# A change to a kernel

A Trainium2 kernel in raw Bass. Each change is traced through the code before it is run; then its result is given, and at the end why.

## The inputs

From the reference program:

~~~python
D_MODEL = 1024
BATCH = 1
SEQ = 512
DEPTH = 2
CHUNK = 64
HEAD_DIM = 64
GROUP_WIDTH = D_MODEL // 4
N_HEADS = GROUP_WIDTH // HEAD_DIM
ROPE_THETA = 10000.0
NEG_INF = -1e30
A_PREV_CHUNKS = 8
REL_CLIP = 128
MLA_NOPE_DIM = HEAD_DIM
MLA_ROPE_DIM = HEAD_DIM // 2
MLA_V_DIM = HEAD_DIM
MLA_Q_RANK = 192
MLA_KV_RANK = 128
Q_BLOCK = 128
SWA_WINDOW = 128
SWA_PREV_CHUNKS = SWA_WINDOW // CHUNK
SWA_KV_HEADS = 2
MEM_LEN = 256
MEM_HEADS = 4
SPLIT_WIDTHS = (
    GROUP_WIDTH, GROUP_WIDTH, GROUP_WIDTH, GROUP_WIDTH,
    MLA_Q_RANK, MLA_KV_RANK, MLA_ROPE_DIM, GROUP_WIDTH,
    GROUP_WIDTH, SWA_KV_HEADS * HEAD_DIM, SWA_KV_HEADS * HEAD_DIM, GROUP_WIDTH,
    GROUP_WIDTH, GROUP_WIDTH,
)
PROJ_WIDTH = sum(SPLIT_WIDTHS)
MIX_WIDTH = D_MODEL
FOURIER_WIDTH = MIX_WIDTH // 2
N_HEADS_2 = (MIX_WIDTH - FOURIER_WIDTH) // HEAD_DIM
N_KV_HEADS = 2
KV_GROUP = N_HEADS_2 // N_KV_HEADS
WINDOW = 128
BLOCK = 128
D_FF = 2816
CONV_WIDTH = 3
EPS = 1e-6
def setup_inputs(seed=0):
    out = dict(first_inputs(seed))
    for name, value in second_inputs(seed + 1).items():
        if name != "x":
            out[name + "_2"] = value
    return out
def setup_inputs(seed=0):
    import zlib
    import numpy as np
    out = dict(_drawn_inputs(seed))
    spreads = {}
    factors = {'rel_bias': 5.623,
     'mla_q_norm': 8.0,
     'w_uq': 2.736,
     'mla_kv_norm': 8.0,
     'swa_sinks': 8.0,
     'norm1_2': 3.302,
     'b_fourier_2': 3.193,
     'q_norm_2': 7.105,
     'k_norm_2': 7.786,
     'sink_2': 8.0,
     'g_fourier_out_2': 6.106,
     'g_attn_out_2': 5.27,
     'norm2_2': 5.481,
     'conv_b_2': 5.363}
    for name, (base, spread) in spreads.items():
        noise = np.random.default_rng([zlib.crc32(name.encode()), seed]).standard_normal(out[name].shape)
        drawn = base * np.exp(spread * noise) if base else spread * noise
        out[name] = __import__('jax').numpy.asarray(drawn.astype(out[name].dtype))
    for name, factor in factors.items():
        out[name] = (out[name] * factor).astype(out[name].dtype)
    return out
~~~

## The kernel

This version passes the check below. Parts that the changes do not touch are left out, as marked.

~~~python
from contextlib import ExitStack
import numpy as np
import concourse.bass as bass
from concourse import mybir
ALU = mybir.AluOpType
ACT = mybir.ActivationFunctionType
AX = mybir.AxisListType
F32 = mybir.dt.float32
F32R = mybir.dt.float32r
I32 = mybir.dt.int32
P = 128
DEPTH = 2
TOK = 512
DM = 1024
KD = DM // P
TT = TOK // P
HD = 64
MEM = 256
FT = 22
HALVES = ((0, 12), (12, 10))
BIAS_ROW = 640
SEQF = 258
SLOT = 2 * 2 * 516
PITCH = SLOT + 48
LINES = 256
W_PHASE = 192
FOLDED = 256
SIN_COLS, EDGE_ROW = 2 * SEQF, 2 * SEQF + 2 * FOLDED
FOLD_COLS = 2 * TOK
UP_WIDTH = 2 * KD * P
HALF_SLOT = KD * P
ALPHA = (2.0 * DEPTH) ** 0.25
NEG = -1e30
RING = 4
PIECES = 8
SCALE_B = float((HD + HD // 2) ** -0.5)
B1_CHUNKS = 19
B2_FIRST, B2_CHUNKS = DEPTH * B1_CHUNKS, 12 + 12 + 8 + 10 + 8
def mem_chunk(l, half):
    return 2 * half + 1 if l == 0 else l * B1_CHUNKS + half
def b1_chunk(l, k):
    return 2 * k if l == 0 and k < 2 else l * B1_CHUNKS + 2 + k
def b2_chunk(l, k):
    return B2_FIRST + l * B2_CHUNKS + k
def segments():
    marks = [(0, True, 2), (b1_chunk(0, AHEAD // 2), True, PIECES), (b1_chunk(1, 0), True, 1),
             (b1_chunk(1, AHEAD // 2), True, PIECES), (b2_chunk(0, 0), True, PIECES), (b2_chunk(0, 2), True, PIECES),
             (b2_chunk(0, 7), "fold", PIECES), (b2_chunk(0, 8), True, PIECES), (b2_chunk(0, 12), None, 0)]
    segs = [(c, end - c, SLOT, "mixed", c, by_act, pieces) for (c, by_act, pieces), (end, _, _) in zip(marks, marks[1:])]
    for l in range(DEPTH):
        if l:
            row = b2_chunk(0, 12) + 12 * (l - 1)
            segs.append((b2_chunk(l, 0), 2, SLOT, "mixed", row, True, 1))
            segs.append((b2_chunk(l, 2), 5, SLOT, "mixed", row + 2, True, PIECES))
            segs.append((b2_chunk(l, 7), 1, SLOT, "mixed", row + 7, "fold", PIECES))
            segs.append((b2_chunk(l, 8), 4, SLOT, "mixed", row + 8, True, PIECES))
        c = b2_chunk(l, 12)
        for n, (f0, nf) in enumerate(HALVES):
            early = 2 if n == 0 else 0
            if early:
                segs.append((c, early, UP_WIDTH, "up", l * FT, True, PIECES))
            segs.append((c + early, nf - early, UP_WIDTH, "up", l * FT + f0 + early, True, 1))
            segs.append((c + nf, KD, nf * P, f"down{n}", l * KD, True, 1))
            c += nf + KD
    return segs
W_IN_TILES = ["aq0", "aq1", "ak0", "ak1", "av0", "av1", "ag0", "ag1", "mq0", "mq1", "mg0", "mg1",
              "bkv", "bq0", "bq1", "ck", "cq0", "cq1", "cv", None, None, None, "cg0", "cg1", "bg0", "bg1"]
AHEAD = 12
CHUNK_CQ, CHUNK_CV, CHUNK_U, CHUNK_CG, CHUNK_BG = 8, 9, 10, 11, 12
OUT_ORDER = [0, 1, 6, 7, 4, 5, 2, 3]
def fourier_units(l):
    units = []
    for n in range(2, 2 * TT):
        units += [[], [("u", l, n % TT, n // TT)]]
    units += [[], [("A", l, 1, 0)]] + [[("A", l, cs, i)] for cs, i in ((0, 0), (1, 1), (0, 1))]
    units += [[("pq", l, n)] for n in range(5)]
    for o in range(4):
        units += [[("yP", l, o)], [("yQ", l, o)]]
    units += [[("y_ms", l)]]
    return units
def b1_units(l):
    units = []
    for t in ("bkv", "bq0", "bq1", "ck"):
        units += [[], [], [], [("w", l, t)]]
    units += [[("lat_ms", l)]] + [[], [], [], [("w", l, "cq0")]]
    units += [[("lat_q", l), ("lat_kv", l)]] + [[], [], [], [("w", l, "cq1")]] + [[], [], [], [("w", l, "cv")]]
    units += [[("uk", l, 0), ("uk", l, 1)], [("uk", l, 2), ("uk", l, 3)], [("tv", l, "cv")]]
    for name in ("uv", "uq"):
        units += [[(name, l, 0), (name, l, 1)], [(name, l, 2), (name, l, 3)]]
    units += [[]]
    for t in ("cg0", "cg1"):
        units += [[], [], [], [("w", l, t)]]
    for t in ("bg0", "bg1"):
# ... lines 94 to 101 stand in the diff
        for name in names:
            b = banks[at[0] % len(banks)]
            take_on(b, name)
            at[0] += 1
    def take_on(b, name):
        plan[name] = (places[0], b, uses[b])
        places[0] += 1
        uses[b] += 1
    def pair_bank(it):
        return (2, 4)[it["n"] // 2 % 2] + it["par"]
    def interleave(pairs, units, block):
        n, left = 0, list(units)
        for t in range(len(pairs) + 2):
            if t < len(pairs):
                for it in pairs[t]:
                    plan[("S", it["n"])] = (None, pair_bank(it), uses[pair_bank(it)])
            if t >= 2 and pairs[t - 2][0]["last"]:
                take_on(n % 2, ("bc", pairs[t - 2][0]["o"]))
                n += 1
            if 1 <= t <= len(pairs):
                for it in pairs[t - 1]:
                    take_on(pair_bank(it), ("T", it["n"]))
            for _ in range(units_in_step(block, pairs, t)):
                for name in left.pop(0) if left else []:
                    take_on(n % 2, name)
                    n += 1
        assert not left
    for l in range(DEPTH):
        for s in range(2):
            take(*[("w", l, t) for t in W_IN_TILES[2 * s:2 * s + 2]])
            if l == 0:
                take(*[(("mk", "mv")[s], l, t) for t in range(2)])
        take(*[("w", l, t) for t in W_IN_TILES[4:AHEAD]], )
        for b in range(2):
            take_on(4 + b, ("tv", l, f"av{b}"))
        at[0] += 2
        interleave(pairs_block1(l), b1_units(l), 1)
        take(*[("wout", l, t) for t in range(KD)])
        ahead = l + 1 < DEPTH
        take(*[("mk", l + 1, 0)] * ahead, ("mean_bc", l), *[("mk", l + 1, 1), ("mv", l + 1, 0)] * ahead, ("var", l), ("ln_bc", l),
             *[("mv", l + 1, 1)] * ahead)
    for l in range(DEPTH):
        take(("q", l, 0), ("q", l, 1))
        take_on(4, ("ms", 2 * l))
        if l == 0:
            take(("q", l, 2))
        take_on(5, ("inv_bc", 2 * l))
        if l:
            take(("q", l, 2))
        take(("q", l, 3), ("k", l), ("v", l))
        for b, name in ((2 + l, ("hms", l)), (0, ("u", l, 0, 0)), (3 - l, ("tv2", l)), (5, ("hmt", l)), (1, ("u", l, 1, 0)), (4, ("k_bc", l))):
            take_on(b, name)
        interleave(pairs_block2(l), fourier_units(l), 2)
        for b, name in ((2, ("yf_bc", l)), (3, ("ya_ms", l)), (4, ("ya_bc", l))):
            take_on(b, name)
        for t in range(KD):
            take_on((0, 1, 3, 2)[t % 4], ("wo", l, t))
        for h, (f0, nf) in enumerate(HALVES):
            for f in range(f0, f0 + nf):
                take(("gate", l, f))
                if f == 1:
                    take_on(5, ("inv_bc", 2 * l + 1))
                take(("val", l, f))
                if f == 0:
                    take_on(4, ("ms", 2 * l + 1))
            take(*[("down", l, h, t) for t in range(KD)])
    return plan
def vector_columns():
    cols, at = {}, 0
    def add(name, n):
        nonlocal at
        cols[name] = (at, n)
        at += n
    for name in ("invf64", "invf32", "eps5", "eps6", "eps6x64"):
        add(name, 1)
    for l in range(DEPTH):
        for name, n in (("gq", 2), ("gkv", 1), ("lng", KD), ("lnb", KD), ("sinkc", 4)):
            add((name, l), n)
        for name, n in (("g1", KD), ("bf", 4), ("qn", 1), ("kn", 1), ("sink2", 8), ("gf", 4),
                        ("ga", 4), ("g2", KD)):
            add((name, l), n)
# ... lines 183 to 188 stand in the diff
    k0 = max(0, qt - 1) if branch in "CW" else 0
    last = min(TT - 1, qt + 1) if branch == "W" else qt
    return k0, last + 1 - k0
def steps_of(branch, groups, n, o):
    out = []
    for pair, heads, tile in groups:
        for qts in STEPS[branch]:
            step = [dict(branch=branch, pair=pair, par=par, tile=tile, sink=branch in "CW", n=n + par, o=o, h=heads[par], subs=[],
                         first=qts == STEPS[branch][0], last=qts == STEPS[branch][-1]) for par in range(2)]
            off = 0
            for qt in qts:
                k0, nb = keys_of(branch, qt)
                for it in step:
                    it["subs"].append(dict(qt=qt, k0=k0, nb=nb, off=off))
                off += nb * P
            for it in step:
                it["width"] = off
            out.append(step)
            n += 2
        o += 1
    return out
def pairs_block1(l):
    out = []
    for b, branch in enumerate("AMCB"):
        groups = [(pair, [pair + 2 * par if branch == "C" else 2 * pair + par for par in range(2)], 2 * "ABCM".index(branch) + pair)
                  for pair in range(2)]
        out += steps_of(branch, groups, 2 * (B1_STEPS * l + len(out)), 8 * l + 2 * b)
    return out
def pairs_block2(l):
    groups = [(t, [t, t + 4], t) for t in range(4)]
    return steps_of("W", groups, 2 * (DEPTH * B1_STEPS + B2_STEPS * l), 8 * DEPTH + 4 * l)
def build(nc, dram, out):
    ring = ring_plan()
    vec_cols, n_vec = vector_columns()
    ctx = ExitStack()
    with ctx:
        base = -(-nc.sbuf_base // 64) * 64
        at = [base]
        def place(name, shape, dt, offset=None, phase=None):
            size = int(np.prod(shape[1:])) * 4
            if phase is not None:
                at[0] += (phase - at[0]) % LINES
            where = at[0] if offset is None else offset
            if offset is None:
                at[0] += -(-size // 32) * 32
            return nc.alloc_sbuf_tensor_at(name, shape, dt, offset=where)
        w_hi = place("w_hi", [P, 2, PITCH], F32R, phase=W_PHASE)
        pad = at[0] - 4 * (PITCH + PITCH - SLOT)
        w_stage = place("w_stage", [P, 2, SLOT], F32, at[0] - 4 * (PITCH - SLOT))
        at[0] += 4 * (2 * SLOT - (PITCH - SLOT))
        w_lo = place("w_lo", [P, 2, PITCH], F32R, phase=W_PHASE)
        at[0] -= 4 * (PITCH - SLOT)
        xt = place("xt", [P, KD, TOK], F32)
        xh = place("xh", [P, KD, TOK], F32R, phase=0)
        xl = place("xl", [P, KD, TOK], F32R)
        g = place("g", [P, KD, TOK], F32)
        probs = place("probs", [P, 3, TOK], F32)
        probs_t = place("probs_t", [P, 2, TOK], F32)
        tmp = place("tmp", [P, 4, TOK], F32)
        pos_i = place("pos_i", [P, TOK], I32, at[0] - 4 * TOK * 4)
        ident = place("ident", [P, P], F32)
        ones = place("ones", [P, 1], F32)
        masks = place("masks", [P, 8, P], F32)
        bias_r = place("bias_r", [P, 4, TOK], F32)
        cos64 = place("cos64", [P, TOK], F32)
        sin64 = place("sin64", [P, TOK], F32)
        cos32 = place("cos32", [P, TOK], F32)
        sin32 = place("sin32", [P, TOK], F32)
        vec = place("vec", [P, n_vec], F32)
        convw = place("convw", [P, DEPTH, FT, 8], F32)
        neg_max = place("neg_max", [P, 2, 8], F32, pad)
        row_sum = place("row_sum", [P, 2, 8], F32, pad + 64)
        row_inv = place("row_inv", [P, 2, 8], F32, pad + 128)
        sink_exp = place("sink_exp", [P, 8], F32)
        neg_sink = place("neg_sink", [P, DEPTH, 12], F32)
        stat = place("stat", [P, 8], F32)
        rtok = place("rtok", [P, 8], F32)
        one_row = place("one_row", [P, 2], F32)
        at[0] += -at[0] % LINES
        union = at[0]
# ... lines 269 to 367 left out
        block = ctx.enter_context(nc.Block())
# ... lines 369 to 386 left out
        @block.sync
# ... lines 388 to 437 left out
        @block.gpsimd
# ... lines 439 to 475 left out
        @block.tensor
        def _(pe):
# ... lines 478 to 518 left out
            def attention(pairs, l, block, between):
                N = len(pairs)
                for t in range(N + 2):
                    if t < N:
# ... lines 523 to 525 left out
                        for n in range(len(it["subs"])):
                            for it in pairs[t]:
                                sub, o = it["subs"][n], acquire(("S", it["n"])) if n == 0 else bank(("S", it["n"]))
                                ins = nc.tensor.matmul(o[:, sub["off"]:sub["off"] + sub["nb"] * P], q_of(it, sub), k_of(it, sub),
                                                       start=True, stop=True, skip_group_check=True)
                                if n == len(it["subs"]) - 1:
                                    ins.then_inc(S("scores_ready"), 1)
                    if t >= 2:
# ... lines 534 to 543 left out
                        for n, sub in enumerate(it["subs"]):
                            cols = slice(sub["qt"] * P, sub["qt"] * P + P)
                            for j in range(sub["nb"]):
                                for it in pair:
# ... lines 548 to 550 left out
                                    if n == len(it["subs"]) - 1 and j == sub["nb"] - 1:
# ... lines 552 to 559 left out
                    for _ in range(units_in_step(block, pairs, t)):
# ... lines 561 to 930 left out
        @block.scalar
        def _(act):
# ... lines 933 to 976 left out
            def attention(pairs, l, block, take_sums, after_out, between):
                N = len(pairs)
                for t in range(N + 4):
                    if t >= 1:
                        for _ in range(units_in_step(block, pairs, t - 1)):
# ... lines 982 to 986 left out
                    if t < N:
                        for it in pairs[t]:
# ... lines 989 to 992 left out
                            for sub in it["subs"]:
# ... lines 994 to 1011 left out
            for l in range(DEPTH):
# ... lines 1013 to 1032 left out
                    act.wait_ge(S("vec_loaded"), 16)
                    act.wait_ge(S("const_loaded"), 16 * 4)
                    rotary_tables()
                for t in range(2):
                    evac(w(f"ag{t}"), g[:, t, :], ACT.Silu)
                round_chunk(b1_chunk(l, 3) + 2)
                for t in range(2):
                    evac(w(f"mq{t}"), qm[:, t, :], scale=0.125)
                round_chunk(b1_chunk(l, 4) + 2)
                for t in range(2):
                    evac(w(f"mg{t}"), g[:, 6 + t, :], ACT.Silu)
                def token_major(name, dst):
                    wait_full(act, name)
                    A(dst, bank(name)[:, :].rearrange("p (j c) -> p j c", j=TT), ACT.Copy).then_inc(freed(name), 1)
                for t in range(2):
                    token_major(("tv", l, f"av{t}"), va[:, :, t * P:t * P + P])
                def later_projections():
                    slot = [0]
                    def until(n):
                        while slot[0] < n:
                            slot[0] += 1
                            yield
                    def round_halves(n, c):
                        for half in range(2):
                            yield from until(n + half)
                            round_chunk(c, half=half)
                    for n, k, name, rows, sq_rows in ((3, 2, "bkv", P, P), (7, 0, "bq0", P, P), (11, 1, "bq1", 96, 64)):
                        if name != "bq0":
                            yield from round_halves(n - 3, b1_chunk(l, 7 if name == "bkv" else 8))
                        yield from until(n)
                        wait_full(act, w(name))
                        chain.step(A(raw[0:rows, k, :], bank(w(name))[0:rows, :], ACT.Copy))
                        A(tmp[0:sq_rows, k, :], bank(w(name))[0:sq_rows, :], ACT.Square).then_inc(freed(w(name)), 1)
                    yield from until(15)
                    evac(w("ck"), kc[:, :])
                    yield from until(16)
                    round_chunk(b1_chunk(l, 9), half=0)
                    wait_full(act, ("lat_ms", l))
                    chain.step(A(stat[:, 0:4], bank(("lat_ms", l))[:, 0:4], ACT.Sqrt, bias=V("eps6"), scale=1024.0 / 192))
                    evac(("lat_ms", l), stat[:, 4:8], ACT.Sqrt, cols=slice(4, 8), bias=V("eps6"), scale=1024.0 / 128)
                    yield from until(17)
                    round_chunk(b1_chunk(l, 9), half=1)
                    yield from until(20)
                    evac(w("cq0"), qc[:, 0, :], scale=0.125)
                    yield from until(24)
                    act.wait_ge(S("pv_done"), 2 * (B1_STEPS * l + 2 * len(STEPS["A"])))
                    for k, (j, rows) in enumerate(((0, P), (1, 64), (2, P))):
                        act.wait_ge(S("lat_normed"), 3 * l + k + 1)
                        A(lat_h[0:rows, j, :], raw[0:rows, j, :], ACT.Copy).then_inc(S("lat_hi"), 1)
                    yield from until(25)
                    evac(w("cq1"), qc[:, 1, :], scale=0.125)
                    yield from until(26)
                    round_chunk(b1_chunk(l, 10), half=0)
                    yield from until(27)
                    round_chunk(b1_chunk(l, 10), half=1)
                    yield from until(29)
                    evac(w("cv"), qb[:, 2, :])
                    for n in range(2):
                        yield from until(30 + n)
                        round_chunk(b1_chunk(l, 11), half=n)
                        for h in (2 * n, 2 * n + 1):
                            evac(("uk", l, h), kb[0:64, h, :], rows=slice(0, 64))
                    yield from until(32)
                    token_major(("tv", l, "cv"), vc[:, :, :])
                    for n in range(2):
                        yield from until(33 + n)
                        for t in (2 * n, 2 * n + 1):
                            evac(("uv", l, t), vb[:, t, :], cols=slice(0, 256))
                    for n in range(2):
                        yield from until(35 + n)
                        for h in (2 * n, 2 * n + 1):
                            evac(("uq", l, h), qb[0:96, h, :], rows=slice(0, 96), scale=SCALE_B)
                    yield from round_halves(38, b1_chunk(l, 12))
                    yield from until(41)
                    evac(w("cg0"), g[:, 4, :])
                    yield from until(45)
                    evac(w("cg1"), g[:, 5, :], ACT.Silu)
                    wait_taken(act, w("cg0"))
                    A(g[:, 4, :], g[:, 4, :], ACT.Silu).then_inc(S("gates_ready"), 1)
                    yield from round_halves(46, b1_chunk(l, 13))
# ... lines 1113 to 1119 stand in the diff
                ahead = l + 1 < DEPTH
                if ahead:
                    load(mem_f[:, :, :], dram["mem"], "mem_loaded")
                    load_bias(l + 1)
                round_chunk(b1_chunk(l, 14))
                round_chunk(b1_chunk(l, 15))
                if ahead:
                    split_memory(l + 1)
                round_chunk(b1_chunk(l, 16))
                if ahead:
                    for half in range(2):
                        round_chunk(mem_chunk(l + 1, half))
                    take_memory(l + 1, 0, 0)
                else:
                    act.wait_ge(S("rope_done"), 11 * DEPTH)
                    load(cos64[:, :], dram["cos_w"], "tables_loaded")
                    load(sin64[:, :], dram["sin_w"], "tables_loaded")
                    load(head_ones[:, :], dram["head_ones"], "tables_loaded")
                if not ahead:
                    for n in range(2):
                        round_chunk(b2_chunk(0, n))
                for k in range(KD):
                    act.wait_ge(S("centred"), KD * l + k + 1)
                    A(g[:, k, :], xt[:, k, :], ACT.Square).then_inc(S("centred_sq"), 1)
                if ahead:
                    take_memory(l + 1, 0, 1)
                    round_chunk(b1_chunk(l + 1, 0))
                    take_memory(l + 1, 1, 0)
                evac(("var", l), stat[:, 4:8], ACT.Sqrt, cols=slice(0, 4), bias=V("eps5"))
                for k in range(KD):
                    act.wait_ge(S("ln_scaled"), KD * l + k + 1)
                    chain.step(A(xt[:, k, :], xt[:, k, :], ACT.Identity, bias=V(("lnb", l), k)))
                    if l + 1 < DEPTH:
                        A(xh[:, k, :], xt[:, k, :], ACT.Copy).then_inc(S("x_hi"), 1)
                    else:
                        A(xh[:, k, :], xt[:, k, :], ACT.Copy, scale=V(("g1", 0), k)).then_inc(S("x_hi"), 1)
                if ahead:
                    take_memory(l + 1, 1, 1)
                    round_chunk(b1_chunk(l + 1, 1))
                else:
                    for k in range(KD):
                        A(g[:, k, :], xt[:, k, :], ACT.Square).then_inc(S("norm_sq"), 1)
            for l in range(DEPTH):
                def norm_std(name, n=4, scale=1.0):
                    wait_full(act, name)
                    A(stat[:, 0:n], bank(name)[:, 0:n], ACT.Sqrt, bias=V("eps6"), scale=scale).then_inc(freed(name), 1)
                norm_std(("ms", 2 * l))
                for t in range(5):
                    name = ("q", l, t) if t < 4 else ("k", l)
                    wait_full(act, name)
                    A(head_sq(t), bank(name)[:, :], ACT.Square).then_inc(S("head_sq"), 1)
                    if t in (1, 3):
                        round_chunk(b2_chunk(l, 2 + t // 2))
                evac(("hms", l), probs[:, 0, :])
                act.wait_ge(S("head_ms"), l + 1)
                chain.step(A(head_inv[:, 0:4, :, :], head_inv[:, 0:4, :, :], ACT.Sqrt, bias=V("eps6x64"), scale=64.0))
                A(head_inv[:, 4, :, :], head_inv[:, 4, :, :], ACT.Sqrt, bias=V("eps6")).then_inc(S("head_std"), 1)
                name = ("tv2", l)
                wait_full(act, name)
                A(v2[:, :, :], bank(name)[:, :].rearrange("p (j c) -> p j c", j=TT), ACT.Copy).then_inc(freed(name), 1)
                def u_side(n):
                    name = ("u", l, n % TT, n // TT)
                    wait_full(act, name)
                    A(eo[:, n % 2, 0, :], bank(name)[:, P:2 * P], ACT.Copy, scale=rtok[:, n % TT:n % TT + 1]).then_inc(S("u_side"), 1)
                def parts(tile, n):
                    return tile[:, n % TT, :].rearrange("p (s c) -> p s c", s=2)[:, :, n // TT * P:n // TT * P + P]
                def u_hi(n):
                    wait_taken(act, ("u", l, n % TT, n // TT))
                    A(parts(u_h, n), eo[:, n % 2, 1:3, :], ACT.Copy).then_inc(S("u_hi"), 1)
                for n in range(2):
                    u_side(n)
                round_chunk(b2_chunk(l, 4))
                def fourier():
                    for n in range(2, 2 * TT):
                        if n == 2:
                            u_hi(0)
                        if n in (4, 5):
                            round_chunk(b2_chunk(l, 5), half=n - 4)
                        yield
                        u_hi(n - 1)
# ... lines 1200 to 1310 left out
        @block.vector
        def _(dve):
# ... lines 1313 to 1370 left out
            def attention(pairs, l, block, finish, between, scale_gate=None):
                N = len(pairs)
                for t in range(N + 5):
                    if t >= 1:
                        for _ in range(units_in_step(block, pairs, t - 1)):
                            next(between, None)
                    if t < N:
                        for it in pairs[t]:
                            dve.wait_ge(S("scores_ready"), it["n"] + 1)
                            for sub in it["subs"]:
# ... lines 1381 to 1418 left out
                                              scalar=neg_sink[:, l, 4 + h:5 + h], op0=ALU.add, op1=ALU.min, accum_out=top)
            sinks = [0]
            def row_sums(pair):
                it = pair[1]
                sums = row_sum[:, it["o"] % 2, :]
                dve.wait_ge(S("exp_done"), it["n"] + 1)
                if it["sink"]:
                    sinks[0] += 2
                    dve.wait_ge(S("sink_exp"), sinks[0])
                    step(v.tensor_tensor(sums, sums, sink_exp[:, :], ALU.add))
                v.reciprocal(row_inv[:, it["o"] % 2, :], sums).then_inc(S("inv_ready"), 1)
            def out_lo(l, n):
                k = OUT_ORDER[n]
                dve.wait_ge(S("mix_hi"), 8 * l + n + 1)
                v.tensor_tensor(xl[:, k, :], g[:, k, :], xh[:, k, :].bitcast(F32), ALU.subtract).then_inc(S("mix_split"), 1)
            def square_sum(n, k):
                dve.wait_ge(S("norm_sq"), KD * n + k + 1)
                if k >= 2:
                    dve.wait_ge(S("sq_sum"), (KD - 1) * n + k - 1)
                v.tensor_tensor(g[:, 0, :], g[:, 0, :], g[:, k, :], ALU.add).then_inc(S("sq_sum"), 1)
            x_stage = [1]
            def x_lo(k, gain=None):
                dve.wait_ge(S("x_hi"), KD * x_stage[0] + k + 1)
                if gain is None:
                    ins = v.tensor_tensor(xl[:, k, :], xt[:, k, :], xh[:, k, :].bitcast(F32), ALU.subtract)
                else:
                    ins = v.scalar_tensor_tensor(out=xl[:, k, :], in0=xt[:, k, :], scalar=V(gain, k), in1=xh[:, k, :].bitcast(F32),
                                                 op0=ALU.mult, op1=ALU.subtract)
                ins.then_inc(S("x_split"), 1)
                if k == KD - 1:
                    x_stage[0] += 1
            for l in range(DEPTH):
                dve.wait_ge(S("bias_loaded"), 16 * (l + 1))
                for h in range(4):
                    step(v.tensor_tensor(bias_r[:, h, P - 1::-1], bias_r[:, h, P - 1::-1], masks[:, 1, :], ALU.add))
                full = slice(0, P)
                rr = slice(64, 96)
                def later_projections():
                    slot = [0]
                    def until(n):
                        while slot[0] < n:
                            slot[0] += 1
                            yield
                    yield from until(16)
                    wait_taken(dve, ("lat_ms", l))
                    v.reciprocal(rtok[:, :], stat[:, :]).then_inc(S("lat_inv"), 1)
                    yield from until(21)
                    name = ("lat_q", l)
                    wait_full(dve, name)
                    v.scalar_tensor_tensor(out=raw[:, 0, :], in0=raw[:, 0, :], scalar=V(("gq", l)), in1=bank(name)[:, :],
                                           op0=ALU.mult, op1=ALU.mult).then_inc(S("lat_normed"), 1)
                    v.scalar_tensor_tensor(out=raw[0:64, 1, :], in0=raw[0:64, 1, :], scalar=V(("gq", l), 1, 1, slice(0, 64)),
                                           in1=bank(name)[0:64, :], op0=ALU.mult, op1=ALU.mult).then_inc(S("lat_normed"), 1)
                    dve.wait_ge(S("lat_normed"), 3 * l + 2)
                    dve.sem_inc(freed(name), 1)
                    name = ("lat_kv", l)
                    wait_full(dve, name)
                    v.scalar_tensor_tensor(out=raw[:, 2, :], in0=raw[:, 2, :], scalar=V(("gkv", l)), in1=bank(name)[:, :],
                                           op0=ALU.mult, op1=ALU.mult).then_inc(S("lat_normed"), 1)
                    dve.wait_ge(S("lat_normed"), 3 * l + 3)
                    dve.sem_inc(freed(name), 1)
                    yield from until(22)
                    dve.wait_ge(S("ck_swapped"), 64 * (l + 1))
                    rope(tmp[:, 3, :], kc[:, :], full, cos64, sin64, [kc[:, :]], "rope_done")
                    dve.wait_ge(S("kr_swapped"), 32 * (l + 1))
                    rope(tmp[rr, 2, :], raw[rr, 1, :], rr, cos32, sin32, [kb[rr, h, :] for h in range(4)], "rope_done")
                    yield from until(25)
                    dve.wait_ge(S("pv_done"), 2 * (B1_STEPS * l + 2 * len(STEPS["A"])))
                    for k, (j, rows) in enumerate(((0, P), (1, 64), (2, P))):
                        dve.wait_ge(S("lat_hi"), 3 * l + k + 1)
                        v.tensor_tensor(lat_l[0:rows, j, :], raw[0:rows, j, :], lat_h[0:rows, j, :].bitcast(F32), ALU.subtract).then_inc(S("lat_split"), 1)
                    yield from until(27)
                    dve.wait_ge(S("cq0_swapped"), 64 * (l + 1))
                    rope(tmp[:, 0, :], qc[:, 0, :], full, cos64, sin64, [qc[:, 0, :]], "rope_done")
                    yield from until(32)
                    dve.wait_ge(S("cq1_swapped"), 64 * (l + 1))
                    rope(tmp[:, 1, :], qc[:, 1, :], full, cos64, sin64, [qc[:, 1, :]], "rope_done")
                    for h in range(4):
                        yield from until(41 + h // 2)
                        if h == 0:
# ... lines 1499 to 1505 stand in the diff
                    if n in (0, 2):
                        for t in range(2):
                            wait_taken(dve, ("w", l, f"{'am'[n // 2]}g{t}"))
                    if n == 4:
                        dve.wait_ge(S("gates_ready"), l + 1)
                        wait_taken(dve, ("w", l, "cg1"))
                    if n >= 6:
                        wait_taken(dve, ("w", l, f"bg{n - 6}"))
                    wait_full(dve, name)
                    v.tensor_tensor(g[:, tile, :], bank(name)[:, :], g[:, tile, :], ALU.mult).then_inc(freed(name), 1)
                def gate_pair(it, part):
                    n, tile = it["o"] % 8, it["tile"]
                    if part == 0:
                        wait_taken(dve, ("bc", it["o"]))
                        dve.wait_ge(S("pv_done"), it["n"] + 1)
                        v.tensor_tensor(g[:, tile, :], o_bank[it["o"] % 2][:, :], g[:, tile, :], ALU.mult).then_inc(S("out_taken"), 1)
                    elif n == 7:
                        out_lo(l, n)
                attention(PAIRS[l], l, 1, gate_pair, later_projections(), scale_gate)
                def centred_pair(k):
                    dve.wait_ge(S("centred_sq"), KD * l + k + 1)
                    v.tensor_tensor(g[:, k - 1, :], g[:, k - 1, :], g[:, k, :], ALU.add).then_inc(S("centred_sum"), 1)
                if l + 1 < DEPTH:
                    memory_lo(l + 1)
                for k in range(KD):
                    wait_full(dve, ("wout", l, k))
                    v.scalar_tensor_tensor(out=xt[:, k, :], in0=xt[:, k, :], scalar=ALPHA, in1=bank(("wout", l, k))[:, :], op0=ALU.mult,
                                           op1=ALU.add).then_inc(freed(("wout", l, k)), 1)
                    if 1 <= k < KD - 1:
                        for j in (k - 1, k):
                            wait_taken(dve, ("wout", l, j))
                        if k >= 2:
                            dve.wait_ge(S("res_sum"), (KD - 2) * l + k - 1)
                        v.tensor_tensor(g[:, 0, :], xt[:, 0, :] if k == 1 else g[:, 0, :], xt[:, k, :], ALU.add).then_inc(S("res_sum"), 1)
                wait_full(dve, ("mean_bc", l))
                for k in range(KD):
                    wait_taken(dve, ("wout", l, k))
                    v.tensor_tensor(xt[:, k, :], xt[:, k, :], bank(("mean_bc", l))[:, :], ALU.subtract).then_inc(S("centred"), 1)
                    if k >= 3 and k % 2 == 1:
                        centred_pair(k - 2)
                centred_pair(KD - 1)
                dve.wait_ge(S("centred"), KD * (l + 1))
                dve.sem_inc(freed(("mean_bc", l)), 1)
                wait_taken(dve, ("var", l))
                v.reciprocal(rtok[:, 0:4], stat[:, 4:8]).then_inc(S("ln_inv"), 1)
                wait_full(dve, ("ln_bc", l))
                for k in range(KD):
                    v.scalar_tensor_tensor(out=xt[:, k, :], in0=xt[:, k, :], scalar=V(("lng", l), k), in1=bank(("ln_bc", l))[:, :],
                                           op0=ALU.mult, op1=ALU.mult).then_inc(S("ln_scaled"), 1)
                    if k >= 2:
                        x_lo(k - 2, None if l + 1 < DEPTH else ("g1", 0))
                dve.wait_ge(S("ln_scaled"), KD * (l + 1))
                dve.sem_inc(freed(("ln_bc", l)), 1)
                for k in range(KD - 2, KD):
                    x_lo(k, None if l + 1 < DEPTH else ("g1", 0))
                if l + 1 == DEPTH:
                    for k in range(1, KD):
                        square_sum(0, k)
            for l in range(DEPTH):
                def norm_inv(n):
                    wait_taken(dve, ("ms", n))
                    v.reciprocal(rtok[:, 0:4], stat[:, 0:4]).then_inc(S("norm_inv"), 1)
                    name = ("inv_bc", n)
                    wait_full(dve, name)
                    v.tensor_copy(tmp[:, 0, :], bank(name)[:, :]).then_inc(freed(name), 1)
                    wait_taken(dve, name)
                def sum_squares(name, squares, k):
                    dve.wait_ge(S(f"{name}_sq"), 4 * l + k + 1)
                    if k >= 2:
                        dve.wait_ge(S(f"{name}_sum"), 2 * l + k - 1)
                    v.tensor_tensor(squares[0], squares[0], squares[k], ALU.add).then_inc(S(f"{name}_sum"), 1)
                def branch_norm(k):
                    bc = ("yf_bc" if k < 4 else "ya_bc", l)
                    wait_full(dve, bc)
                    v.scalar_tensor_tensor(out=g[:, k, :], in0=g[:, k, :], scalar=V(("gf" if k < 4 else "ga", l), k % 4), in1=bank(bc)[:, :],
                                           op0=ALU.mult, op1=ALU.mult).then_inc(S("mix_normed"), 1)
                def mix_lo(k):
                    dve.wait_ge(S("mix_hi"), KD * (DEPTH + l) + k + 1)
                    v.tensor_tensor(mix_l[:, k, :], g[:, k, :], mix_h[:, k, :].bitcast(F32), ALU.subtract).then_inc(S("mix_split"), 1)
                norm_inv(2 * l)
# ... lines 1586 to 1895 left out
~~~

## The check

Each version is built for the chip and then run in the instruction-level simulator with its race detector on. The run must end, and the outputs must be finite and agree with the reference within bounds. A version can fail by a data race, a semaphore race, a deadlock, NaN or inf, wrong values, a read of memory that it has not written, or a refusal by the build. The simulator fills memory that was never written with NaN and refuses most reads of bytes that still belong to an earlier tile. The race detector takes semaphore waits and drains, with what follows from them, as order. Queue order serves between TensorE's matmuls and transposes, except in the row-tile case below; on another engine it does not order a compute instruction's write after an earlier compute instruction's read, whatever the distance. It also counts as data races, when nothing orders them, two engines on one PSUM bank and 32-partition quadrant, reads included; two matmuls from different row tiles of one tiling mode into one bank and quadrant; and two Pool instructions in which different Q7 cores both read or both write the same 16 partitions, the cores being counted from each operand's start partition. A wait on an engine's compute instruction covers its earlier compute instructions. Most reads of SBUF or PSUM bytes last written under another tensor's name are refused, padding included.

## Change 1, to the kernel above

~~~diff
--- before.py
+++ after.py
@@ -94,8 +94,9 @@
         units += [[]] * 7 + [[("w", l, t)]]
     return units
 def units_in_step(block, pairs, t):
-    spans = len(pairs[t][0]["subs"]) if t < len(pairs) else 1
-    return spans * (3 if block == 1 and t < len(STEPS["A"]) else 2)
+    if block == 1:
+        return B1_UNITS[t] if t < len(B1_UNITS) else 2
+    return 2 * len(pairs[t][0]["subs"]) if t < len(pairs) else 2
 def ring_plan():
     plan, uses, at, places = {}, [0] * 8, [0], [0]
     def take(*names, banks=range(RING)):
@@ -183,6 +184,7 @@
     return cols, at
 STEPS = {"A": ((3,), (0, 2), (1,)), "B": ((3,), (0, 2), (1,)), "M": ((0, 1), (2, 3)), "C": ((0, 1), (2, 3)), "W": ((0, 3), (1,), (2,))}
 B1_STEPS, B2_STEPS = 2 * sum(len(STEPS[b]) for b in "AMCB"), 4 * len(STEPS["W"])
+B1_UNITS = (3, 6, 3, 2, 4, 2) + (4, 5, 5, 5) + (4, 4, 3, 2) + (2, 2, 1, 1, 2, 1, 1)
 def keys_of(branch, qt):
     if branch == "M":
         return 0, 2
@@ -1113,7 +1115,7 @@
                     for t in range(2):
                         yield from until(53 + 8 * t)
                         evac(w(f"bg{t}"), g[:, 2 + t, :], ACT.Silu)
-                    yield from until(66)
+                    yield from until(62)
                     for n in range(7):
                         split_out(l, n)
                 attention(PAIRS[l], l, 1, lambda it: None, lambda it: split_out(l, 7) if it["o"] % 8 == 7 else None, later_projections())
@@ -1499,7 +1501,7 @@
                             dve.wait_ge(S("uq_swapped"), 32 * (l + 1))
                         rope(tmp[rr, h, :], qb[rr, h, :], rr, cos32, sin32, [qb[rr, h, :]], "rope_done")
                     for n in range(7):
-                        yield from until(66 + 2 * ((n + 1) // 2))
+                        yield from until(61 + 2 * min(2, (n + 1) // 2))
                         out_lo(l, n)
                 def scale_gate(it):
                     n, tile, name = it["o"] % 8, it["tile"], ("bc", it["o"])
~~~

### Trace

1. Hunks in diff order.
- `units_in_step`: block 1 now reads `B1_UNITS[t]`, then 2. Block 2 is unchanged. The plan, PE, scalar and vector all use it.
- `B1_UNITS`: 21 entries. They change which units fall in each step, and so the order of ring banks 0 and 1 against "bc".
- Scalar: the gate before `split_out(l, 0..6)` moves from 66 to 62 (writes xh, increments mix_hi).
- Vector: the gates before `out_lo(l, 0..6)` become 61, 63, 63, 65, 65, 65, 65 (writes xl, increments mix_split).

2. Unit count. Four weights at 4 slots give 16; lat_ms is 17, cq0 21, latents 22, cq1 26, cv 30, uk 31 and 32, tv 33, uv 34 and 35, uq 36 and 37, an empty one 38, cg0 42, cg1 46, bg0 54, bg1 62. Block 1 has 6+4+4+6 = 20 steps.
- New running sums: t=5 20, t=6 24, t=7 29, t=8 34, t=9 39, t=10 43, t=11 47, t=12 50, t=13 52, t=14 54, t=16 57, t=18 60, t=19 61, t=20 62, t=21 64, t=22 66, t=23 68.
- Plan and PE run `range(len(pairs) + 2)`, so they have 64 calls for 62 units; `assert not left` holds.

3. Do the generators finish? `until(n)` yields n times in all, so its code runs in call n+1. Scalar runs t to 23 and takes units of t-1, up to 22: 66 calls. `until(62)` needs call 63. Vector runs t to 24: 68 calls, and `until(65)` needs 66. Nothing is dropped.

4. Do units still precede their attention consumers?
- C scores start at t=10. The cq1 rope is call 33 and tv cv call 33; the sum through t=8 is already 34.
- B scores start at t=14. The last q ropes are calls 42 and 43, and 52 are done through t=13.
- `gates_ready` comes in scalar call 46, at scalar t=12; the first C output ends at step 11, with its bc at PE t=13.
- bg0 is call 54, scalar t=15; its bc is at PE t=18.
- bg1 is call 62, scalar t=21; its bc is at PE t=21. `wait_taken(dve, ("w", l, f"bg{n - 6}"))` orders the gate in any case.

5. Latent overlay: scalar call 25 and vector call 26 both fall at their t=8. Each waits for pv_done of 12 more, which PE gives with PV(5) at t=7. The heavier PE step t=8 (units 30 to 34, eight names on two banks) is drained by scalar at t=9; scores(8) and T(7) are issued before those units, so scalar is not held behind them.

6. Can split_out overwrite xh while bg1 still reads it? Slot 62 looks tight. Call 62 holds `evac(w(f"bg{t}"), ...)`, which waits on the full bank, so all bg1 matmuls are complete before call 63. This closes on that wait, not on the step number. For xl, `dve.wait_ge(S("mix_hi"), 8 * l + n + 1)` comes after that scalar wait, so the order carries over.

7. Does the new skew lock? Vector call 62 is at vector t=21 (units of t=20) and blocks on mix_hi 8l+1. Scalar makes it in call 63, at scalar t=22. Scalar must therefore pass t=21 without vector's t=21 tail.
- Scalar t=21 head: bg1 from PE t=20. PE t=20 issues no scores, and does T(19) and PV(18). In steady state the copies of T(18) have to precede the wait for scores(21), so they lie in vector t=20 or earlier if vector has a share.
- Scalar t=21 tail: no exponentials remain; `take_sums` is None. The tail lines are left out. `after_out` acts only for o%8 == 7, whose last step is 19; the loop bound N+4 suggests t=23.
- split_out(0) needs only the first A output, long taken.

8. Later gates: vector t=22 (call 64) needs mix_hi 3 and t=23 (call 66) needs 7. split_out(6) needs B's first output, ending at step 16. With `range(N + 5)` and two parts, part 0 belongs near t-3, vector t=19, ahead of either wait. No cycle shows.

9. Order of counts: split_out(7) has to follow split_out(6). The seven are issued in scalar's t=22 head, and output 19 cannot be taken until after PV(19) at PE t=21. On vector, out_lo(6) is at t=23's head; out_lo(7) is part 1, near t=24. mix_hi and mix_split keep their order.

10. Ring: bc(6) at PE t=18, bg1 at t=20, bc(7) at t=21 alternate over banks 0 and 1 through the one plan that all engines read, so uses and free counts agree.

11. Weighing: no operand or buffer is new, and values are unchanged. The riskiest point is vector's wait on mix_hi one step ahead of scalar's split, with scalar's tail unseen. The riskiest access, the xh overwrite, is closed by the full-bank wait in bg1's evac. The forecast is a pass, with deadlock as the leftover risk.

Verdict before the run: it passes the check (chance of passing: 83 in 100).

### Result

The version passed the check.

## Why change 1 passed

A near version failed with a data race:

~~~text
RaceCondition: Single-core race (core 0)
READ(xl_54) without proper synchronization with prior op WRITE(xl_54) which is DVE instruction #267, but this READ is only synchronized with DVE instructions through #266.
Prior Instruction I-10452 : DVE TensorTensor wait:S[mix_hi]>=4 out=[dt.float32r@xl_54_set+3584:[[4096, 128], [1, 512]]] in=[dt.float32@g_55_set+3584:[[4096, 128], [1, 512]], dt.float32@xh_53_set+3584:[[4096, 128], [1, 512]]] op=AluOpType.subtract  update:S[mix_split]++1
[cut]
~~~

From that version to this one:

~~~diff
--- before.py
+++ after.py
@@ -185,5 +185,5 @@
 STEPS = {"A": ((3,), (0, 2), (1,)), "B": ((3,), (0, 2), (1,)), "M": ((0, 1), (2, 3)), "C": ((0, 1), (2, 3)), "W": ((0, 3), (1,), (2,))}
 B1_STEPS, B2_STEPS = 2 * sum(len(STEPS[b]) for b in "AMCB"), 4 * len(STEPS["W"])
-B1_UNITS = (3, 6, 3, 2, 4, 2) + (4, 4, 5, 4) + (4, 4, 4, 3) + (2, 2, 1, 1, 2, 1, 1)
+B1_UNITS = (3, 6, 3, 2, 4, 2) + (4, 5, 5, 5) + (4, 4, 3, 2) + (2, 2, 1, 1, 2, 1, 1)
 def keys_of(branch, qt):
     if branch == "M":
@@ -1502,5 +1502,5 @@
                         rope(tmp[rr, h, :], qb[rr, h, :], rr, cos32, sin32, [qb[rr, h, :]], "rope_done")
                     for n in range(7):
-                        yield from until(62 + 2 * ((n + 1) // 2))
+                        yield from until(61 + 2 * min(2, (n + 1) // 2))
                         out_lo(l, n)
                 def scale_gate(it):
~~~

The tightest place is the vector queue's end of block 1. `mix_split` is a bare count, so `out_lo` for n = 0 to 6 must precede `out_lo(l, 7)`, which `gate_pair` issues outside the generator. The line `yield from until(61 + 2 * min(2, (n + 1) // 2))` keeps this: the gates are 61, 63, 63, 65, 65, 65, 65. The printed running total is 62 units at t=20, then 64, 66 and 68, and vector consumes units of t-1. So the last four run in call 66, at the head of vector t=23. The kernel before the change also reached its last one (call 73 of 76) at that head.

The near version's gates were 62, 64, 64, 66, 66, 68, 68. At t=23's head only n = 0, 1, 2 had run; n = 3 and 4 came in call 67, at t=24. Its message names `mix_hi]>=4` and offset 3584, that is k=7, n=3, as DVE #267, with the read covered only through #266. Likely #266 was `out_lo(l, 7)`, whose increment made the fourth `mix_split`. Gate 68 needs call 69, so n = 5 and 6 are not reached within the 68 printed calls of the step loop. The near `B1_UNITS` also reaches 62 at t=20, so the gates make the difference. The rule comes from the message; the counts come from the code.

On a chip. No chip run of this version is shown, and a pass in the simulator leaves that open.

The trace in hindsight. Step 3's call counts decided it, with step 9's order of increments. Step 9's "out_lo(7) is part 1, near t=24" was a guess on left-out lines. The near run points to t=23: at t=24's tail, n = 3 would already have made the fourth `mix_split`. Step 9's conclusion still holds, because `out_lo(6)` is at t=23's head, but its margin is the rest of one step. Step 11 named the `mix_hi` wait and the xh overwrite as riskiest, not this count. Steps 7 and 8 leaned on unseen tails; the pass settles their deadlock doubt for the simulator. No recounted number is false.

To carry over. When units per step or generator gates change, count the consumer's calls to the last gate, and check that each gated increment is still issued before an increment of the same semaphore made outside the generator.
